# Rework of background modulation loads, weight hi/lo splitting through an accumulating DMA, and a new place for the last feed-forward group of layer 0

A Trainium2 kernel in Tile, reviewed for correctness before it was run.

## The reference

~~~python
import math
import jax, jax.numpy as jnp
from jax import lax
import numpy as np
D_MODEL = 1024
BATCH = 1
SEQ = 512
DEPTH = 2
DEC_BATCH = 1
DEC_SEQ = 512
PAST_LEN = 128
N_MIXERS = 2
N_RET_LAYERS = (DEPTH + 1) // 2
N_ATT_LAYERS = DEPTH // 2
GRID_W = 64
ROPE_THETA = 10000.0
EPS = 1e-6
RET_HEADS = 4
RET_DK = D_MODEL // RET_HEADS
RET_DV = 2 * D_MODEL // RET_HEADS
RET_CHUNK = 128
RET_IN = 2 * RET_HEADS * RET_DK + 2 * RET_HEADS * RET_DV
ATT_HD = 128
ATT_Q_HEADS = D_MODEL // ATT_HD
ATT_KV_HEADS = 2
ATT_GROUP = ATT_Q_HEADS // ATT_KV_HEADS
ATT_IN = (ATT_Q_HEADS + 2 * ATT_KV_HEADS) * ATT_HD
ATT_BLOCK = 128
D_FF = 4 * D_MODEL
kernel_name = 'hybrid_retention_gqa_adaln_encoder'
def rmsnorm(x, g):
    xf = x.astype(jnp.float32)
    y = xf * lax.rsqrt(jnp.mean(xf * xf, axis=-1, keepdims=True) + EPS)
    return (y * g.astype(jnp.float32)).astype(x.dtype)
def axial_rope_tables(n_tokens, head_dim):
    rows = n_tokens // GRID_W
    row = jnp.repeat(jnp.arange(rows, dtype=jnp.float32), GRID_W)
    col = jnp.tile(jnp.arange(GRID_W, dtype=jnp.float32), rows)
    nf = head_dim // 4
    inv = ROPE_THETA ** (-jnp.arange(nf, dtype=jnp.float32) / nf)
    ar = row[:, None] * inv[None, :]
    ac = col[:, None] * inv[None, :]
    return (jnp.cos(ar), jnp.sin(ar), jnp.cos(ac), jnp.sin(ac))
def _rot(seg, cos, sin):
    a, b = jnp.split(seg, 2, axis=-1)
    cos = cos[:, None, :]
    sin = sin[:, None, :]
    return jnp.concatenate([a * cos - b * sin, a * sin + b * cos], axis=-1)
def apply_axial_rope(x, tables):
    cos_r, sin_r, cos_c, sin_c = tables
    xf = x.astype(jnp.float32)
    half = xf.shape[-1] // 2
    return jnp.concatenate([_rot(xf[..., :half], cos_r, sin_r),
                            _rot(xf[..., half:], cos_c, sin_c)], axis=-1)
def adaln(c, w, b):
    mod = jax.nn.silu(c.astype(jnp.float32)) @ w.astype(jnp.float32) + b.astype(jnp.float32)
    return [m[:, None, :] for m in jnp.split(mod, 6, axis=-1)]
def retention(h, w_in, decay_logit, w_out, rope):
    b, n, _ = h.shape
    f32 = jnp.float32
    proj = h @ w_in
    q, k, v, g = jnp.split(proj, [RET_HEADS * RET_DK, 2 * RET_HEADS * RET_DK,
                                  2 * RET_HEADS * RET_DK + RET_HEADS * RET_DV], axis=-1)
    q = apply_axial_rope(q.reshape(b, n, RET_HEADS, RET_DK), rope) * (RET_DK ** -0.5)
    k = apply_axial_rope(k.reshape(b, n, RET_HEADS, RET_DK), rope)
    v = v.reshape(b, n, RET_HEADS, RET_DV).astype(f32)
    nc = n // RET_CHUNK
    def to_chunks(t):
        return t.reshape(b, nc, RET_CHUNK, RET_HEADS, t.shape[-1]).transpose(1, 0, 3, 2, 4)
    qc, kc, vc = to_chunks(q), to_chunks(k), to_chunks(v)
    log_g = -jax.nn.softplus(-decay_logit.astype(f32))
    lf, lb = log_g[0], log_g[1]
    idx = jnp.arange(RET_CHUNK, dtype=f32)
    diff = idx[:, None] - idx[None, :]
    d_fwd = jnp.where(diff >= 0, jnp.exp(lf[:, None, None] * jnp.maximum(diff, 0.0)), 0.0)
    d_bwd = jnp.where(diff < 0, jnp.exp(lb[:, None, None] * jnp.maximum(-diff, 0.0)), 0.0)
    scores = jnp.einsum('nbhjd,nbhld->nbhjl', qc, kc) * (d_fwd + d_bwd)
    inner = jnp.einsum('nbhjl,nbhle->nbhje', scores, vc)
    qdec_f = jnp.exp(lf[:, None] * (idx + 1.0))[:, :, None]
    kdec_f = jnp.exp(lf[:, None] * (RET_CHUNK - 1.0 - idx))[:, :, None]
    cdec_f = jnp.exp(lf * RET_CHUNK)[:, None, None]
    qdec_b = jnp.exp(lb[:, None] * (RET_CHUNK - idx))[:, :, None]
    kdec_b = jnp.exp(lb[:, None] * idx)[:, :, None]
    cdec_b = jnp.exp(lb * RET_CHUNK)[:, None, None]
    def fwd_step(state, xs):
        qi, ki, vi = xs
        out = jnp.einsum('bhjd,bhde->bhje', qi * qdec_f, state)
        state = state * cdec_f + jnp.einsum('bhld,bhle->bhde', ki * kdec_f, vi)
        return state, out
    def bwd_step(state, xs):
        qi, ki, vi = xs
        out = jnp.einsum('bhjd,bhde->bhje', qi * qdec_b, state)
        state = state * cdec_b + jnp.einsum('bhld,bhle->bhde', ki * kdec_b, vi)
        return state, out
    state0 = jnp.zeros((b, RET_HEADS, RET_DK, RET_DV), f32)
    _, cross_f = lax.scan(fwd_step, state0, (qc, kc, vc))
    _, cross_b = lax.scan(bwd_step, state0, (qc, kc, vc), reverse=True)
    y = (inner + cross_f + cross_b).transpose(1, 0, 3, 2, 4).reshape(b, n, RET_HEADS, RET_DV)
    mu = jnp.mean(y, axis=-1, keepdims=True)
    var = jnp.mean(jnp.square(y - mu), axis=-1, keepdims=True)
    y = (y - mu) * lax.rsqrt(var + EPS)
    y = y.reshape(b, n, RET_HEADS * RET_DV) * jax.nn.silu(g.astype(f32))
    return y.astype(h.dtype) @ w_out
def attention(h, w_in, q_gain, k_gain, w_out, rope):
    b, n, _ = h.shape
    proj = h @ w_in
    q, k, v = jnp.split(proj, [ATT_Q_HEADS * ATT_HD, (ATT_Q_HEADS + ATT_KV_HEADS) * ATT_HD], axis=-1)
    q = apply_axial_rope(rmsnorm(q.reshape(b, n, ATT_Q_HEADS, ATT_HD), q_gain), rope) * (ATT_HD ** -0.5)
    k = apply_axial_rope(rmsnorm(k.reshape(b, n, ATT_KV_HEADS, ATT_HD), k_gain), rope)
    v = v.reshape(b, n, ATT_KV_HEADS, ATT_HD)
    qb_all = q.reshape(b, n // ATT_BLOCK, ATT_BLOCK, ATT_KV_HEADS, ATT_GROUP, ATT_HD).swapaxes(0, 1)
    def block(qb):
        s = jnp.einsum('bqhgd,bkhd->bhgqk', qb, k)
        p = jax.nn.softmax(s.astype(jnp.float32), axis=-1)
        return jnp.einsum('bhgqk,bkhd->bqhgd', p.astype(v.dtype), v)
    o = lax.map(block, qb_all)
    o = o.swapaxes(0, 1).reshape(b, n, ATT_Q_HEADS * ATT_HD)
    return o.astype(h.dtype) @ w_out
def mlp(h, w1, w2):
    return jnp.square(jax.nn.relu(h @ w1)) @ w2
def trunk(x, c, mod_w, mod_b, norm1_g, norm2_g, ret_w_in, ret_decay, ret_w_out,
          att_w_in, att_q_gain, att_k_gain, att_w_out, mlp_w1, mlp_w2, final_g):
    n = x.shape[1]
    rope_ret = axial_rope_tables(n, RET_DK)
    rope_att = axial_rope_tables(n, ATT_HD)
    for i in range(DEPTH):
        sh1, sc1, g1, sh2, sc2, g2 = adaln(c, mod_w[i], mod_b[i])
        h = (rmsnorm(x, norm1_g[i]) * (1.0 + sc1) + sh1).astype(x.dtype)
        j = i // N_MIXERS
        if i % N_MIXERS == 0:
            m = retention(h, ret_w_in[j], ret_decay[j], ret_w_out[j], rope_ret)
        else:
            m = attention(h, att_w_in[j], att_q_gain[j], att_k_gain[j], att_w_out[j], rope_att)
        x = (x + g1 * m).astype(x.dtype)
        h = (rmsnorm(x, norm2_g[i]) * (1.0 + sc2) + sh2).astype(x.dtype)
        x = (x + g2 * mlp(h, mlp_w1[i], mlp_w2[i])).astype(x.dtype)
    return rmsnorm(x, final_g)
def setup_inputs(seed: int = 0) -> dict:
    key = jax.random.key(seed)
    ks = jax.random.split(key, 18)
    f32 = jnp.float32
    def nrm(k, shape, fan_in):
        return jax.random.normal(k, shape, f32) * (fan_in ** -0.5)
    gam_f = 1.0 - 2.0 ** (-5.0 - np.arange(RET_HEADS))
    gam = np.stack([gam_f, gam_f[::-1]])
    base = jnp.asarray(np.log(gam / (1.0 - gam)), f32)
    ret_decay = base[None] + 0.1 * jax.random.normal(ks[9], (N_RET_LAYERS, 2, RET_HEADS), f32)
    return {
        'x_prompt': jax.random.normal(ks[0], (BATCH, SEQ, D_MODEL), f32),
        'x_sample': jax.random.normal(ks[1], (DEC_BATCH, DEC_SEQ, D_MODEL), f32),
        'c_prompt': jax.random.normal(ks[2], (BATCH, D_MODEL), f32),
        'c_sample': jax.random.normal(ks[3], (DEC_BATCH, D_MODEL), f32),
        'mod_w': nrm(ks[4], (DEPTH, D_MODEL, 6 * D_MODEL), D_MODEL),
        'mod_b': 0.02 * jax.random.normal(ks[5], (DEPTH, 6 * D_MODEL), f32),
        'norm1_g': 1.0 + 0.05 * jax.random.normal(ks[6], (DEPTH, D_MODEL), f32),
        'norm2_g': 1.0 + 0.05 * jax.random.normal(ks[7], (DEPTH, D_MODEL), f32),
        'ret_w_in': nrm(ks[8], (N_RET_LAYERS, D_MODEL, RET_IN), D_MODEL),
        'ret_decay': ret_decay,
        'ret_w_out': nrm(ks[10], (N_RET_LAYERS, RET_HEADS * RET_DV, D_MODEL), RET_HEADS * RET_DV),
        'att_w_in': nrm(ks[11], (N_ATT_LAYERS, D_MODEL, ATT_IN), D_MODEL),
        'att_q_gain': 1.0 + 0.05 * jax.random.normal(ks[12], (N_ATT_LAYERS, ATT_HD), f32),
        'att_k_gain': 1.0 + 0.05 * jax.random.normal(ks[13], (N_ATT_LAYERS, ATT_HD), f32),
        'att_w_out': nrm(ks[14], (N_ATT_LAYERS, ATT_Q_HEADS * ATT_HD, D_MODEL), ATT_Q_HEADS * ATT_HD),
        'mlp_w1': nrm(ks[15], (DEPTH, D_MODEL, D_FF), D_MODEL),
        'mlp_w2': nrm(ks[16], (DEPTH, D_FF, D_MODEL), D_FF),
        'final_g': 1.0 + 0.05 * jax.random.normal(ks[17], (D_MODEL,), f32),
    }
def reference(x_prompt, x_sample, c_prompt, c_sample, mod_w, mod_b, norm1_g, norm2_g,
              ret_w_in, ret_decay, ret_w_out, att_w_in, att_q_gain, att_k_gain, att_w_out,
              mlp_w1, mlp_w2, final_g):
    y_prompt = trunk(x_prompt, c_prompt, mod_w, mod_b, norm1_g, norm2_g, ret_w_in, ret_decay,
                     ret_w_out, att_w_in, att_q_gain, att_k_gain, att_w_out, mlp_w1, mlp_w2, final_g)
    y_sample = trunk(x_sample, c_sample, mod_w, mod_b, norm1_g, norm2_g, ret_w_in, ret_decay,
                     ret_w_out, att_w_in, att_q_gain, att_k_gain, att_w_out, mlp_w1, mlp_w2, final_g)
    return (y_prompt, y_sample)
_drawn_inputs = setup_inputs
def setup_inputs(seed=0):
    import zlib
    import numpy as np
    out = dict(_drawn_inputs(seed))
    spreads = {}
    factors = {'att_q_gain': 8.0, 'att_k_gain': 8.0}
    for name, (base, spread) in spreads.items():
        noise = np.random.default_rng([zlib.crc32(name.encode()), seed]).standard_normal(out[name].shape)
        drawn = base * np.exp(spread * noise) if base else spread * noise
        out[name] = __import__('jax').numpy.asarray(drawn.astype(out[name].dtype))
    for name, factor in factors.items():
        out[name] = (out[name] * factor).astype(out[name].dtype)
    return out
~~~

## The kernel before

This version passed the check below.

Parts that the change does not touch are left out, as marked.

~~~python
from contextlib import ExitStack, contextmanager
import concourse.bass as bass
import concourse.tile as tile
from concourse import mybir
from concourse._compat import with_exitstack
F32 = mybir.dt.float32
F32R = mybir.dt.float32r
BF16 = mybir.dt.bfloat16
I32 = mybir.dt.int32
AF = mybir.ActivationFunctionType
ALU = mybir.AluOpType
AX = mybir.AxisListType
P = 128
T = 512
KD = 8
EPS = 1e-6
ORDER_FIRST = "q0 q1 z0 q2 z1 z2 q3 z3"
ORDER = "g1 g2 g3 q0 z0 q1 z1 q2 z2 z3 q3"
PACE = 0.55
PACE_LAST = 1.0
SQ_W = 8
SQ_RAW = 3
SQ_SUM = 4
SQ_F = 15
HEADS_FIRST = 30
@with_exitstack
def kernel_body(
    ctx: ExitStack,
    tc: tile.TileContext,
    xs,
    cs,
    modw,
    modb,
    n1g,
    n2g,
    fg,
    wq0,
    wri,
    rdec,
    wro,
    wai,
    qgain,
    kgain,
    wao,
# ... lines 45 to 51 left out
):
# ... lines 53 to 58 left out
    strict = [True]
    def ld(dst, src):
        ins = nc.sync.dma_start(dst, src)
        if strict[0]:
            tc.keep_in_program_order(ins)
        ld.last = ins
    const = ctx.enter_context(tc.tile_pool(name="const", bufs=1))
    rp = ctx.enter_context(tc.tile_pool(name="rp", bufs=48))
    fp = ctx.enter_context(tc.tile_pool(name="fp", bufs=12))
    pp = ctx.enter_context(tc.tile_pool(name="pp", bufs=8))
    sm = ctx.enter_context(tc.tile_pool(name="sm", bufs=6))
    line = sm.tile([P, 48], F32, name="line", bufs=1)
    nc.vector.memset(line, 0.0)
    mixer = ExitStack()
    def mixer_pools(**kw):
        return [mixer.enter_context(tc.tile_pool(name=n, bufs=b, **kw)) for n, b in (("xfp", 3), ("wp", 4), ("rawp", 2))]
    xfp, wp, rawp = mixer_pools()
    dp = mixer.enter_context(tc.tile_pool(name="dp", bufs=1))
    psa = ctx.enter_context(tc.tile_pool(name="psa", bufs=4, space=bass.MemoryType.PSUM))
    dram = ctx.enter_context(tc.tile_pool(name="dram", bufs=1, space=bass.MemoryType.DRAM))
    def rtile():
        return rp.tile([P, T], F32R, tag="r", name="r")
    def sftile():
        return rp.tile([P, T], F32, tag="r", name="rs")
    def ftile():
        return fp.tile([P, T], F32, tag="f", name="f")
    def r2tile():
        return r2p.tile([P, T], F32R, tag="r2", name="r2")
    def f2tile():
        return f2p.tile([P, T], F32, tag="f2", name="f2")
    ps = {}
    @contextmanager
    def banks_of(**tags):
        with ExitStack() as st:
            for t, n in tags.items():
                ps[t] = st.enter_context(tc.tile_pool(name="ps" + t, bufs=n, space=bass.MemoryType.PSUM))
# ... lines 95 to 97 left out
    def bank(t):
        return ps[t].tile([P, T], F32, tag=t, name="p" + t)
    def mbank():
        return bank("m") if "m" in ps else abank()
    def ptile():
        return pp.tile([P, T], F32, tag="p", name="p")
    def xtile():
        return xfp.tile([P, T], F32, tag="x", name="xf")
    def abank():
        return psa.tile([P, T], F32, tag="a", name="pa")
    def small(w):
        return sm.tile([P, w], F32, tag=f"s{w}", name=f"s{w}")
    dec = const.tile([P, 8], F32)
    lg = const.tile([P, 8], F32)
    nc.scalar.dma_start(dec, rdec.to_broadcast([P, 8]))
    ident = const.tile([P, P], F32)
    ones = const.tile([P, P], F32)
    nc.vector.memset(ones, 1.0)
    mhalf = const.tile([P, 16], F32)
    nc.vector.memset(mhalf, -0.5)
    mb_sb = const.tile([P, 96], F32)
    gn_sb = const.tile([P, 5, KD], F32)
    bg, loaded = [], []
    pace = [0.0, 0.0]
    def bg_dot():
        if loaded:
            f, hv = loaded.pop()
            f(hv)
    def bg_load():
        if bg:
            f, g = bg.pop(0)
            loaded.append((g, f()))
    def tick(ins):
        pace[1] += pace[0]
        if pace[1] >= 1.0:
            with tc.issue_after(ins.ins):
                bg_dot()
            bg_load()
            pace[1] -= 1.0
    def flush():
        while bg or loaded:
            bg_dot()
            bg_load()
    sq = {}
    def rawtile():
        return sq["p"].tile([P, 1024], F32, tag="raw", name="rawq", bufs=SQ_RAW)
    def wtile():
        return sq["p"].tile([P, T], F32R, tag="w", name="wh", bufs=SQ_W)
    def sumtile():
        return sq["s"].tile([P, T], F32, tag="sum", name="sum")
    def sqtile():
        return sq["f"].tile([P, T], F32R, tag="sf", name="sf")
    def wk(w, k):
        if isinstance(w, list):
            w, k = w[k // 4], k % 4
        return tuple(z[:, k * P:(k + 1) * P] for z in w)
    def piece(src, alloc=None):
        if sq:
            raw = rawtile()
            ld(raw, src)
            return [split(raw[:, t * T:(t + 1) * T], alloc or wtile) for t in range(2)]
        hi, lo, ins = load_piece(src)
        tick(ins)
        return hi, lo
    def load_piece(src):
        raw = rawp.tile([P, 1024], F32, tag="raw", name="raw")
        ld(raw, src)
        hi = wp.tile([P, 1024], F32R, tag="whi", name="whi")
        lo = wp.tile([P, 1024], F32R, tag="wlo", name="wlo")
        act(hi, raw, AF.Copy)
        ins = tt(lo, raw, hi.bitcast(F32), ALU.subtract)
        return hi, lo, ins
    def piece2(src, pages):
        if not pages:
            hi, lo = piece(src)
            return [(hi[:, t * T:(t + 1) * T], lo[:, t * T:(t + 1) * T]) for t in range(2)]
        raw = rawp.tile([P, 1024], F32, tag="raw", name="raw")
        ld(raw, src)
        return [split(raw[:, t * T:(t + 1) * T]) for t in range(2)]
    def mm3(ps, a, b, first, last):
        mm(ps, a[0], b[0], start=first, stop=False)
        mm(ps, a[0], b[1], start=False, stop=False)
        return mm(ps, a[1], b[0], start=False, stop=last)
    def split(src_f32, alloc=None):
        alloc = alloc or rtile
        hi, lo = alloc(), alloc()
        split.last = act(hi, src_f32, AF.Copy)
        split.dve = tt(lo, src_f32, hi.bitcast(F32), ALU.subtract)
        return hi, lo
    def rsqrt_small(v, w, pool=False):
        y = small(w)
        if pool:
            rsqrt_small.last = nc.gpsimd.tensor_tensor(y, v, mhalf[:, 0:w], ALU.pow)
            return y
        a, b = small(w), small(w)
# ... lines 193 to 200 left out
        return y
    def fetch(src, alloc=xtile, eng=nc.gpsimd):
        t = alloc()
        eng.dma_start(t, src)
        return t
    class Stats:
# ... lines 207 to 229 left out
        def spread(self, dg, sb=False):
            bc = mbank()
            mm(bc, ones, dg, start=True, stop=True)
            if not sb:
                return bc
            bs = ftile()
            act(bs, bc, AF.Copy)
            return bs
    def modulate(x, s, b, bc):
# ... lines 239 to 241 left out
        act(hi, u, AF.Identity, bias=b)
        modulate.last = stt(lo, u, b, hi.bitcast(F32), ALU.add, ALU.subtract)
        return hi, lo
    def modulate_pool(x, s, b, bc):
        u, full, hi, lo = ftile(), ftile(), rtile(), rtile()
        nc.gpsimd.tensor_tensor(u, x, bc, ALU.mult)
        act(hi, u, AF.Identity, bias=b, scale=s)
        act(full, u, AF.Identity, bias=b, scale=s)
        tt(lo, full, hi.bitcast(F32), ALU.subtract)
        return hi, lo
    def stats_of(tiles):
# ... lines 253 to 256 left out
    def modulate_keep(x, s, b, bc, dst):
# ... lines 258 to 260 left out
        act(full, u, AF.Identity, bias=b)
        tt(lo, full, hi.bitcast(F32), ALU.subtract)
        nc.gpsimd.dma_start(dst, full)
        return hi, lo
    class Norm:
# ... lines 266 to 272 left out
        def m(self, n=KD):
            for k in range(len(self.h), min(KD, len(self.h) + n)):
                a = (self.tiles(k), self.s[:, k:k + 1], self.b[:, k:k + 1], self.bc)
                if self.keep is not None:
                    self.h.append(modulate_keep(*a, self.keep[k]))
                    continue
                f = modulate_pool if k in self.pool else modulate
                self.h.append(f(*a))
        def steps(self, per=2):
# ... lines 282 to 284 left out
            yield
            while len(self.h) < KD:
                self.m(per)
                yield
# ... lines 289 to 291 left out
    def cond(s):
        halves = []
        for hf in range(2):
            c = f2tile()
            th = f2tile()
            ld(c, cs[s:s + 1, hf * T:(hf + 1) * T].to_broadcast([P, T]))
            act(th, c, AF.Tanh, scale=0.5)
            stt(c, th, 1.0, c, ALU.add, ALU.mult)
            halves.append(c)
        return halves
    def cond_row(s):
        halves = []
        for hf in range(2):
            c, th = sftile(), sftile()
            ld(c[0:1, :], cs[s:s + 1, hf * T:(hf + 1) * T])
            act(th[0:1, :], c[0:1, :], AF.Tanh, scale=0.5)
            stt(c[0:1, :], th[0:1, :], 1.0, c[0:1, :], ALU.add, ALU.mult)
            ps = abank()
            mm(ps, ones[0:1, :], c[0:1, :], start=True, stop=True)
            w = f2tile()
            act(w, ps, AF.Copy)
            halves.append(w)
        return halves
    modc = {}
    gain_of = {(0, 1): 0, (1, 1): 1, (0, 4): 2, (1, 4): 3}
    def dot(a, w, cb, k):
        for hf in range(2):
            junk = sm.tile([P, T], BF16, tag="junk", name="junk", bufs=1)
            stt(junk, w[hf], 0.5, cb[hf], ALU.mult, ALU.mult, accum_out=a[:, 2 * k + hf:2 * k + hf + 1])
    def mod_cols(a, layer, ch, s, k0, k1):
        col = modc[layer, ch, s]
        av = a.rearrange("p (k t) -> p k t", t=2)
        c0 = layer * 48 + ch * KD
        c = col[:, k0:k1]
        tt(c, av[:, k0:k1, 0], mb_sb[:, c0 + k0:c0 + k1], ALU.add)
        tt(c, c, av[:, k0:k1, 1], ALU.add)
        gi = gain_of.get((layer, ch))
        if gi is not None:
            stt(c, c, 1.0, gn_sb[:, gi, k0:k1], ALU.add, ALU.mult)
    def new_col(layer, ch, s):
        modc[layer, ch, s] = const.tile([P, KD], F32, name=f"mc{layer}_{ch}_{s}")
    def mod_chunk(cb, layer, ch, seqs=(0, 1), alt=False):
        accs = {s: small(2 * KD) for s in seqs}
        for s in seqs:
            new_col(layer, ch, s)
        def load(k):
            get = xtile if alt and k % 2 else f2tile
            hv = [get(), get()]
            for hf in range(2):
                nc.gpsimd.dma_start(hv[hf], modw[layer, ch * KD + k][:, hf * T:(hf + 1) * T])
            return hv
        def step(k, hv):
            for s in seqs:
                dot(accs[s], hv, cb[s], k)
            if k == KD - 1:
                for s in seqs:
                    mod_cols(accs[s], layer, ch, s, 0, KD)
        for k in range(KD):
            bg.append((lambda k=k: load(k), lambda hv, k=k: step(k, hv)))
    def decay_logs():
        gs, gt = nc.gpsimd.tensor_scalar, nc.gpsimd.tensor_tensor
        a, u, w = small(8), small(8), small(8)
        gs(a, dec, -1.0, 0.0, ALU.mult, ALU.add)
        tt(a, a, dec, ALU.max)
        act(u, a, AF.Exp, scale=-1.0)
        gs(w, u, 2.0, 0.0, ALU.add, ALU.add)
        nc.vector.reciprocal(w, w)
        gt(u, u, w, ALU.mult)
        gt(w, u, u, ALU.mult)
        nc.vector.memset(a, 1.0 / 23)
        for n in range(10, -1, -1):
            gt(a, a, w, ALU.mult)
            gs(a, a, 1.0, 1.0 / (2 * n + 1), ALU.mult, ALU.add)
        gt(a, a, u, ALU.mult)
        r = small(8)
        ts(r, dec, -1.0, 0.0, ALU.mult, ALU.max)
        gs(a, a, -2.0, 0.0, ALU.mult, ALU.add)
        gt(lg, a, r, ALU.subtract)
    strip_pool = [None]
    def decay_strip(h, alloc=None):
        get = ld if alloc else nc.gpsimd.dma_start
        alloc = alloc or ftile
        d = dp.tile([P, 896], F32, tag="d", name="dstrip")
        for hf in range(2):
# ... lines 376 to 378 left out
            get(b[:, 0:448], posneg[1][:, sl])
            nc.gpsimd.tensor_scalar(a[:, 0:448], a[:, 0:448], lg[:, h:h + 1], 0.0, ALU.mult, ALU.add)
            nc.gpsimd.tensor_scalar(b[:, 0:448], b[:, 0:448], lg[:, 4 + h:5 + h], 0.0, ALU.mult, ALU.add)
            strip_pool[0] = nc.gpsimd.tensor_tensor(d[:, sl], a[:, 0:448], b[:, 0:448], ALU.add)
            act(d[:, sl], d[:, sl], AF.Exp)
        return d
    class Ret:
        def __init__(self, s, x, h):
            self.s, self.x, self.h = s, x, h
        def rope(self, a, b):
            t1, t2 = ftile(), ftile()
            tt(t1, a, rope_c, ALU.mult)
            tt(t2, b, rope_s, ALU.mult)
            tt(t1, t1, t2, ALU.subtract)
            ra = split(t1)
            t3, t4 = ftile(), ftile()
# ... lines 395 to 445 left out
        def g_ev(self, e, ps):
            if e == 0:
                self.g2 = []
            g2 = ftile()
            act(g2, ps, AF.Tanh, scale=0.5)
            stt(g2, g2, 1.0, ps, ALU.add, ALU.mult)
            self.g2.append(g2)
# ... lines 453 to 455 left out
        def y(self, n):
# ... lines 457 to 474 left out
            for j in range(4):
                t = ftile()
                act(t, banks[j], AF.Identity, bias=nb[:, j:j + 1], scale=r[:, j:j + 1])
                self.t.append(t)
        def tz(self, es):
# ... lines 480 to 502 left out
    class Mlp:
# ... lines 504 to 542 left out
        def group(self, g):
# ... lines 544 to 548 left out
            for i in range(4):
                w = self.w2(g, i)
                for s in range(2):
                    self.down(w, i, s)
        def ups(self, g, s, fs):
            if fs[0] == 0:
                self.hh[s] = []
            for f in fs:
                self.up(self.w1(g, f), s)
        def downs(self, g, s, after=None):
            for i in range(4):
                self.down(self.w2(g, i), i, s, after)
                yield
    def product(ps, w, form, first):
        n = len(form)
        for k in range(n):
# ... lines 565 to 569 left out
    def seven(load1, load2, form, done):
# ... lines 571 to 574 left out
        A = abank()
# ... lines 576 to 580 left out
        B = mbank()
# ... lines 582 to 594 left out
        Y = mbank()
# ... lines 596 to 609 left out
    def in_turn(units, after):
        units = list(units)
        def go(n, *js):
            for j in js:
                if 0 <= n < len(units):
                    run(units[n], 1)
                    after(n, j)
        for n in range(len(units) + 1):
            go(n, 1, 2)
            go(n - 1, 4)
# ... lines 620 to 622 left out
    def combine(b11, b12, b21, b22, get, over=False):
        t1, t2 = get(), get()
        t3, t4 = (b12, b21) if over else (get(), get())
        tt(t1, b11, b12, ALU.subtract)
        stt(t2, t1, -1.0, b22, ALU.mult, ALU.subtract)
        tt(t3, b22, b12, ALU.subtract)
        stt(t4, t2, -1.0, b21, ALU.mult, ALU.subtract)
        return {5: t1, 6: t2, 7: t3, 4: t4}
    class Wide:
# ... lines 632 to 635 left out
        def h_forms(self, k):
            m = self.m
            if k == 0:
                self.f = {i: [] for i in (1, 2, 3, 4, 5, 6, 7)}
            for i, t in combine(*self.b.pop(0), ftile, True).items():
                self.f[i].append(split(t, self.place(i, k)))
            self.f[1].append(m.h[0][k])
            self.f[2].append(m.h[0][k + 4])
            self.f[3].append(m.h[1][k + 4])
        def up(self, f0, f1, n, whole):
            m, out = self.m, self.hhpark[n]
            u = {}
            def put(i, t):
                nc.gpsimd.dma_start(out[i - 1], t)
            def done(i, ps):
                if i == 1:
                    u[1] = ftile()
                    act(u[1], ps, AF.Copy)
                elif i == 2:
                    tt(u[1], ps, u[1], ALU.add)
# ... lines 656 to 660 left out
                elif i == 6:
                    u[2] = ftile()
                    act(u[2], ps, AF.Copy)
                elif i == 5:
                    u[5] = ps
                elif i == 7:
                    c = ftile()
                    act(c, ps, AF.Copy)
                    tt(c, u[5], c, ALU.add)
                    b = ptile()
# ... lines 671 to 673 left out
                elif i == 4:
                    r, b = ftile(), ptile()
                    act(r, ps, AF.Relu, scale=-1.0)
                    act(b, r, AF.Square)
                    u[21] = b
                    put(2, b)
                else:
                    tt(u[2], ps, u[2], ALU.add)
                    b = ptile()
                    stt(b, u[2], 0.0, u[2], ALU.max, ALU.mult)
                    if not whole:
                        put(4, b)
                        return
                    for i, t in combine(u[11], b, u[21], u[22], ftile).items():
                        put(i, t)
            L = m.L
            return seven(lambda t: ld(t, w1[L, f0]), lambda t: ld(t, w1[L, f1]),
                         lambda i: self.f[i], done)
        def fetch_form(self, src, j):
            tiles = []
            for k in range(4):
                hi, lo = self.place(j, k)(), self.place(j, k)()
                nc.gpsimd.dma_start(lo.bitcast(F32), src(k))
                tiles.append((hi, lo))
            def cut():
                for hi, lo in tiles:
                    raw = lo.bitcast(F32)
                    act(hi, raw, AF.Copy)
                    tt(lo, raw, hi.bitcast(F32), ALU.subtract)
            return tiles, cut
        def down(self, c, g, i):
            m = self.m
            L = m.L
            def form(j):
                return self.forms[c][j]
            def add(ps, s, t, neg):
                o = 2 * i + t
                x, gate = m.x[s][o], (self.neg if neg else lambda s: modc[L, 5, s])(s)
                stt(x, ps, gate[:, o:o + 1], x, ALU.mult, ALU.add)
            def done(j, ps):
                if j in (1, 2):
                    add(ps, 0, 0, False)
                elif j in (6, 3):
                    add(ps, 1, 0, False)
                elif j in (7, 5):
                    add(ps, 1, 1, True)
                else:
                    add(ps, 0, 1, True)
            def load(t):
                return lambda r: ld(r.rearrange("p (g c) -> p g c", g=2),
                                    w2[L, g:g + 2, i][:, :, t * T:(t + 1) * T].rearrange("g p c -> p g c"))
            return seven(load(0), load(1), form, done)
        def neg(self, s):
            return self.ng[s]
        def negate(self):
            self.ng = []
            for s in range(2):
                t = const.tile([P, KD], F32, name=f"ng{self.m.L}_{s}")
                ts(t, modc[self.m.L, 5, s], -1.0, None, ALU.mult)
                self.ng.append(t)
    def wide_mlp(wide, m):
        pairs = [(8 * c + k + 4, 8 * c + k + 8) for c in range(3) for k in range(4)] + [(28, 29), (30, 31)]
        units = [wide.up(f0, f1, n, n < 12) for n, (f0, f1) in enumerate(pairs)]
        first = len(units)
        units += [wide.down(c, 1 + 2 * c, i) for c in range(3) for i in range(4)]
        wide.forms = [{}, {}, {}]
        late = []
        m.x, m.hh = [[], []], [[], []]
        def fetch_x(i):
            for s, alloc in ((0, ftile), (1, ptile)):
                m.x[s] += [fetch(park[s][2 * i + t], alloc) for t in range(2)]
        def after(n, j):
            for e in late:
                e[0] -= 1
            if late and late[0][0] <= 0:
                late.pop(0)[1]()
            if n == first - 1 and j == 6:
                fetch_x(0)
            if n == first and j == 5:
                fetch_x(1)
            if first < n < first + 3 and j == 1:
                fetch_x(n - first + 1)
            c, i = divmod(n - first + 1, 4)
            if i or not 0 <= c < 4:
                return
            if c < 3:
                wide.forms[c][j], cut = wide.fetch_form(lambda k: wide.hhpark[4 * c + k][j - 1], j)
            elif j < 3:
                s = j - 1
                m.hh[s], cut = wide.fetch_form(
                    lambda k: wide.hhpark[12 + k // 2][(0, 3, 1, 2)[2 * (k % 2) + s]], 1)
            else:
                return
            late.append([3, cut])
        in_turn(units, after)
        while late:
            late.pop(0)[1]()
    wide_pools = ExitStack()
    def wide_stage(m, st1):
        mixer.close()
        sq["f"] = wide_pools.enter_context(tc.tile_pool(name="sf", bufs=SQ_F, reuse_waits="tile"))
        sq["s"] = wide_pools.enter_context(tc.tile_pool(name="su", bufs=SQ_SUM, reuse_waits="tile"))
        sq["p"] = wide_pools.enter_context(tc.tile_pool(name="sq", bufs=1, reuse_waits="tile"))
        nm = Norm(st1, lambda k: m.x[1][k], modc[m.L, 4, 1], modc[m.L, 3, 1], True, keep=hparks[m.L][1])
        m.h[1] = nm.h
        wide = Wide(m, hparks[m.L], hhparks[m.L], lambda i, k: sqtile if i == 6 or (i == 5 and k < 3) else rtile)
        wide.negate()
        d = m.downs(0, 0, lambda o: nc.gpsimd.dma_start(park[0][o], m.x[0][o]))
        run(d, 1)
        nm.a()
# ... lines 784 to 789 left out
        wide.h_fetch(0)
        m.ups(0, 1, [0])
        wide.h_fetch(1)
        m.ups(0, 1, [1])
        wide.h_forms(0)
        m.ups(0, 1, [2])
        wide.h_fetch(2)
        m.ups(0, 1, [3])
        wide.h_forms(1)
        d = m.downs(0, 1, lambda o: nc.gpsimd.dma_start(park[1][o], m.x[1][o]))
        run(d, 1)
        wide.h_fetch(3)
# ... lines 802 to 806 left out
    def attn_tables():
# ... lines 808 to 811 left out
        for i, gain in enumerate((qgain, kgain)):
            gb = sm.tile([P, P], F32, tag="gb", name="gb", bufs=1)
# ... lines 814 to 816 left out
            else:
                c2, s2 = ct, st_
            v4 = lambda t: t.rearrange("p (j d) -> p j d", d=P)
            tt(v4(c2), v4(ct), gb.unsqueeze(1).to_broadcast([P, 4, P]), ALU.mult)
            for lo in (0, 64):
# ... lines 822 to 826 left out
    class Att:
# ... lines 828 to 830 left out
        def proj(self, c):
# ... lines 832 to 845 left out
            ssq = small(n)
            raw = []
            for j in range(4):
                t = ftile()
                act(t, banks[j], AF.Copy)
                raw.append(t)
            for j in range(4):
                sq = ftile()
                for i in range(nh):
                    act(sq[:, i * P:(i + 1) * P], raw[j][:, i * P:(i + 1) * P], AF.Square,
                        accum_out=ssq[:, j * nh + i:j * nh + i + 1])
            v = small(n)
            ts(v, ssq, 1.0 / P, EPS, ALU.mult, ALU.add)
            r = rsqrt_small(v, n)
            ct, st_ = self.tabs[1 if c == 2 else 0]
            q3 = lambda t: t[:, 0:nw].rearrange("p (h d) -> p h d", d=P)
            if c == 2:
                self.v = []
                for jj in range(2):
                    hi, lo = rtile(), rtile()
                    for t in range(2):
                        src = raw[2 * jj + t][:, 256:512]
                        dst = slice(t * 256, (t + 1) * 256)
                        act(hi[:, dst], src, AF.Copy)
                        tt(lo[:, dst], src, hi[:, dst].bitcast(F32), ALU.subtract)
                    self.v.append((hi, lo))
            else:
                rq = const.tile([P, n], F32, name=f"rq{self.s}_{c}")
# ... lines 874 to 877 left out
            for j in range(4):
                if j == 2:
                    yield
                qn, t1 = raw[j], ftile()
                if c == 2:
                    rb = r[:, j * nh:(j + 1) * nh].unsqueeze(2).to_broadcast([P, nh, P])
# ... lines 884 to 938 left out
        def heads(self):
            with tc.high_priority(HEADS_FIRST):
                self.soft(0)
            for n in range(8):
# ... lines 943 to 948 left out
                yield
        def out(self, src, dst, st):
            g1 = modc[1, 2, self.s]
            for o in range(KD):
# ... lines 953 to 975 left out
    hparks = [[dram.tile([KD, P, T], F32, name=f"hpark{L}_{i}") for i in range(2)] for L in range(2)]
    hhparks = [[dram.tile([7, P, T], F32, name=f"hhpark{L}_{i}") for i in range(14)] for L in range(2)]
    park = [dram.tile([KD, P, T], F32, name=f"park{i}") for i in range(4)]
    f2_ctx = tc.tile_pool(name="f2p", bufs=8)
    f2p = f2_ctx.__enter__()
    x0 = [ptile() for _ in range(KD)]
    cb = [cond_row(0), None]
    for k in range(KD):
        ld(x0[k], xs[0][k])
    ld(ident, ident_d)
    r = Ret(0, x0, [])
    ma = {ch: small(2 * KD) for ch in (0, 1)}
    for ch in (0, 1):
        new_col(0, ch, 0)
    mw = {}
    def mods_load(*ks):
        for k in ks:
            for ch in (1, 0):
                mw[k, ch] = [sftile(), sftile()]
                for hf in range(2):
                    ld(mw[k, ch][hf], modw[0, ch * KD + k][:, hf * T:(hf + 1) * T])
    def mods_dots(k):
        for ch in (1, 0):
            dot(ma[ch], mw.pop((k, ch)), cb[0], k)
        for ch in (1, 0):
            mod_cols(ma[ch], 0, ch, 0, k, k + 1)
    st0 = stats_of(x0)
    mods_load(0)
# ... lines 1004 to 1010 left out
    for i in range(4):
        for t in range(2):
            k = 2 * i + t
            sc, sh = modc[0, 1, 0][:, k:k + 1], modc[0, 0, 0][:, k:k + 1]
            if t == 0 and i:
                wq = piece2(wq0[i], i == 3)
                wv = piece2(wri[0, 4 + i], i == 3)
                if i < 3:
                    mods_load(k + 2, k + 3)
            if k == 0:
                r.h.append(modulate(x0[k], sc, sh, bc))
                bs = ftile()
                act(bs, bc, AF.Copy)
                mods_dots(1)
                wv = piece2(wri[0, 4], False)
                mods_load(2, 3)
            else:
                xb, full = sftile(), sftile()
                if k <= 3:
                    nc.gpsimd.tensor_tensor(xb, x0[k], bs, ALU.mult)
                else:
                    tt(xb, x0[k], bs, ALU.mult)
                hi, lo = rtile(), rtile()
                act(hi, xb, AF.Identity, bias=sh, scale=sc)
                act(full, xb, AF.Identity, bias=sh, scale=sc)
                modulate.last = tt(lo, full, hi.bitcast(F32), ALU.subtract)
                r.h.append((hi, lo))
            if k < KD - 2:
                with tc.issue_after(modulate.last.ins):
                    mods_dots(k + 2)
            if k == 7:
                with tc.issue_after(st0.rs.ins):
                    decay_logs()
            if k == KD - 1:
# ... lines 1045 to 1064 left out
    r.g_ev(2, g2)
    with tc.issue_after(split.dve.ins), tc.issue_after(first_ld.ins):
        cb[1] = cond(1)
    mod_chunk(cb, 0, 2, (0,), True)
    pace[0] = 1.0
    mlps = [Mlp(0), Mlp(1)]
    m = mlps[0]
    for step in range(8):
        s, n = divmod(step, 4)
        nm = None
        r.scores(n, strip)
        if step == 3:
            with tc.issue_after(first_pool.ins):
                s1 = stats_of(fetch(xs[1][k]) for k in range(KD))
            nm = Norm(s1, lambda k: fetch(xs[1][k]),
                      modc[0, 1, 1], modc[0, 0, 1], True)
            r1 = Ret(1, None, nm.h)
        if step == 7:
            nm = Norm(stats_of(fetch(park[0][k]) for k in range(KD)), lambda k: fetch(park[0][k]),
                      modc[0, 4, 0], modc[0, 3, 0], True, keep=hparks[0][0])
            m.h[0] = nm.h
        if step > 0:
            r.v(n)
        if nm is not None:
            nm.a()
        r.g(n, [0] if step else [3])
        if nm is not None:
            nm.c()
        r.y(n)
        if nm is not None:
            nm.m()
        if step < 7:
            strip = decay_strip((n + 1) % 4)
        if step == 7:
            r.g(n, [1, 2, 3])
        if step < 7:
            nxt = r1 if step == 3 else r
            n1 = (n + 1) % 4
            for t in (ORDER if step else ORDER_FIRST).split():
                i = int(t[1])
                if t[0] == "q":
                    nxt.qk(n1, i)
                elif t[0] == "z":
                    r.tz([i])
                else:
                    r.g(n, [i])
            if step == 0:
                flush()
                mod_chunk(cb, 0, 1, (1,))
                mod_chunk(cb, 0, 0, (1,))
                pace[0] = PACE
            if step == 2:
                flush()
                mod_chunk(cb, 0, 2, (1,))
                for ch in (4, 3, 5):
                    mod_chunk(cb, 0, ch)
                for ch in (1, 0, 2, 3, 4, 5):
                    mod_chunk(cb, 1, ch)
                pace[0] = PACE_LAST
            if step == 3:
                while len(bg) > 71 or (loaded and len(bg) == 72):
                    bg_dot()
                    bg_load()
            if step == 6:
                while len(bg) > 47 or (loaded and len(bg) == 48):
                    bg_dot()
                    bg_load()
            if step == 3:
                r.out(n, lambda o: nc.gpsimd.dma_start(park[0][o], x0[o]))
                r1.x = [fetch(xs[1][k], ptile) for k in range(KD)]
                r = r1
            else:
                r.out(n)
        else:
            m.x[1] = r.x
            m.ups(0, 0, [0])
            r.tz([0, 1])
            m.ups(0, 0, [1])
            r.tz([2, 3])
            m.ups(0, 0, [2])
            st1 = Stats()
            r.out(n, lambda o: st1.add(r.x[o]))
            with tc.issue_after(r.last.ins):
                m.x[0] = [fetch(park[0][k], ftile, nc.scalar) for k in range(KD)]
            m.ups(0, 0, [3])
            flush()
    f2_ctx.__exit__(None, None, None)
    wide_stage(m, st1)
    st = [Stats(), Stats()]
    def parker(s):
        def after(o):
            st[s].add(m.x[s][o])
            nc.gpsimd.dma_start(park[s][o], m.x[s][o])
        return after
    run(m.downs(7, 0, parker(0)))
    nm = Norm(st[0], lambda k: m.x[0][k], modc[1, 1, 0], modc[1, 0, 0], True)
    d = m.downs(7, 1, parker(1))
    run(d, 1)
    nm.a()
    run(d, 1)
    nm.c()
    nm.m(4)
    run(d, 1)
    nm.m()
    run(d)
    wide_pools.close()
    sq.clear()
    xfp, wp, rawp = mixer_pools(reuse_waits="tile")
    r2p = mixer.enter_context(tc.tile_pool(name="r2p", bufs=8, reuse_waits="tile"))
    psm_ctx.__exit__(None, None, None)
    pst_ctx = banks_of(s=2, t=2)
    pst_ctx.__enter__()
    tabs = attn_tables()
    a0 = Att(0, nm.h, tabs)
    nm1 = Norm(st[1], lambda k: fetch(park[1][k]), modc[1, 1, 1], modc[1, 0, 1], True)
    a1 = Att(1, nm1.h, tabs)
    p2, p0, p1 = a0.proj(2), a0.proj(0), a0.proj(1)
    q2, q0, q1 = a1.proj(2), a1.proj(0), a1.proj(1)
    def part(g, n):
        for _ in range(n):
            run(g, 1)
            yield
    def zipped(g, h):
        for _ in range(3):
            run(h, 1)
            yield
            run(g, 1)
            yield
        run(g)
        run(h, 1)
        yield
    run(p2, 4)
    run(zipped(p2, p0))
    run(zipped(p0, p1))
    def fill():
        yield from p1
        yield from nm1.steps(4)
        yield from part(q2, 4)
        yield from zipped(q2, q0)
    f = fill()
    weave(a0.heads(), f)
    run(f)
    m = mlps[1]
    st = [Stats(), Stats()]
    with tc.issue_after(a0.last.ins):
        run(q0)
    o0 = a0.out(park[0], park[2], st[0])
    run(q1, 4)
    run(o0, 1)
    run(q1, 1)
    run(o0, 1)
    run(q1)
    nm = Norm(st[0], lambda k: fetch(park[2][k]), modc[1, 4, 0], modc[1, 3, 0], True, keep=hparks[1][0])
    m.h[0] = nm.h
    def fill():
        yield from o0
        yield from nm.steps(4)
        for f in range(4):
            m.ups(0, 0, [f])
            yield
    f = fill()
    weave(a1.heads(), f)
    run(f)
    run(a1.out(park[1], park[3], st[1]))
    with tc.issue_after(a1.last.ins):
        m.x[0] = [fetch(park[2][k], ftile) for k in range(KD)]
        m.x[1] = [fetch(park[3][k], ptile) for k in range(KD)]
    pst_ctx.__exit__(None, None, None)
    psm_ctx = banks_of(m=4)
# ... lines 1234 to 1242 left out
    st = [Stats(), Stats()]
    run(m.downs(7, 0, lambda o: st[0].add(m.x[0][o])))
    f = finish(0, st[0])
    ws = [m.w2(7, i, rtile) for i in range(4)]
    lead = [f]
    x, g2 = m.x[1], modc[1, 5, 1]
    def last_downs(b0, b1, prev=None):
        hs, nb = slice(b0 * P, b1 * P), b1 - b0
        H = nb * P
        acc = ftile()
        vs = [mbank() for _ in range(nb)]
        for o in range(KD):
# ... lines 1255 to 1261 left out
            if 0 < o < KD - 1:
                tt(acc[:, 0:H], acc[:, 0:H], sq[:, 0:H], ALU.add)
            if o == KD - 2 or o == KD - 1:
                src = acc if o == KD - 2 else sq
                for b in range(nb):
                    mm(vs[b][:, 0:1], src[:, b * P:(b + 1) * P], ones[:, 0:1],
                       start=o == KD - 2, stop=o == KD - 1)
            if prev and o >= 2:
                run(prev, 1)
            if lead and o in (2, 4):
                run(lead[0], 1)
        if prev:
# ... lines 1274 to 1282 left out
    def last_out(hs, dg):
        bc = mbank()
        H = hs.stop - hs.start
# ... lines 1286 to 1291 left out
    a = last_downs(0, 2)
    run(lead.pop())
    b = last_downs(2, 4, last_out(*a))
    run(last_out(*b))
    wide_pools.close()
    psm_ctx.__exit__(None, None, None)
def _rope_consts():
    import numpy as np
    row = np.repeat(np.arange(8, dtype=np.float32), 64)
    col = np.tile(np.arange(64, dtype=np.float32), 8)
# ... lines 1302 to 1313 left out
def _layout(inp):
    import numpy as np
    A = {k: np.asarray(v) for k, v in inp.items()}
# ... lines 1317 to 1365 left out
def kernel(**inputs):
# ... lines 1367 to 1373 left out
    for name, a in _layout(inputs).items():
        a = _np.ascontiguousarray(a)
        arrays[f"in_{name}_dram"] = a
        args.append(nc.dram_tensor(f"in_{name}_dram", a.shape, _mybir.dt.from_np(a.dtype), kind="ExternalInput").ap())
    out = nc.dram_tensor("out_0_dram", (2, 8, 128, 512), F32, kind="ExternalOutput").ap()
# ... lines 1379 to 1385 left out
~~~

## The change

The change takes work off the vector engine and fills gaps in the schedule. The low half of each weight split in `load_piece` is now built by a scaled scalar-engine copy followed by an accumulating DMA of the same weights. The background modulation queue may hold one load in each of two pools, and from the flush in step 0 on it is filled once and is drained at a single pace. In layer 0 the eighth feed-forward group leaves the Strassen-style wide stage: its up-projections overlap the next norm, and its down-projections for the second sequence are streamed under the first attention heads.

~~~diff
--- before.py
+++ after.py
@@ -15,10 +15,9 @@
 KD = 8
 EPS = 1e-6
 ORDER_FIRST = "q0 q1 z0 q2 z1 z2 q3 z3"
 ORDER = "g1 g2 g3 q0 z0 q1 z1 q2 z2 z3 q3"
-PACE = 0.55
-PACE_LAST = 1.0
+PACE = 0.88
 SQ_W = 8
 SQ_RAW = 3
 SQ_SUM = 4
 SQ_F = 15
@@ -120,25 +119,27 @@
     bg, loaded = [], []
     pace = [0.0, 0.0]
     def bg_dot():
         if loaded:
-            f, hv = loaded.pop()
+            f, hv, _ = loaded.pop(0)
             f(hv)
     def bg_load():
-        if bg:
-            f, g = bg.pop(0)
-            loaded.append((g, f()))
+        while bg and (not loaded or (len(loaded) == 1 and loaded[0][2] != bg[0][2])):
+            f, g, home = bg.pop(0)
+            loaded.append((g, f(), home))
+    def bg_until(n):
+        while len(bg) + len(loaded) > n:
+            bg_dot()
+            bg_load()
     def tick(ins):
         pace[1] += pace[0]
         if pace[1] >= 1.0:
             with tc.issue_after(ins.ins):
                 bg_dot()
             bg_load()
             pace[1] -= 1.0
     def flush():
-        while bg or loaded:
-            bg_dot()
-            bg_load()
+        bg_until(0)
     sq = {}
     def rawtile():
         return sq["p"].tile([P, 1024], F32, tag="raw", name="rawq", bufs=SQ_RAW)
     def wtile():
@@ -164,9 +165,10 @@
         ld(raw, src)
         hi = wp.tile([P, 1024], F32R, tag="whi", name="whi")
         lo = wp.tile([P, 1024], F32R, tag="wlo", name="wlo")
         act(hi, raw, AF.Copy)
-        ins = tt(lo, raw, hi.bitcast(F32), ALU.subtract)
+        ins = act(lo, raw, AF.Copy, scale=-1.0)
+        nc.gpsimd.dma_start(lo, src, accum_op=ALU.add)
         return hi, lo, ins
     def piece2(src, pages):
         if not pages:
             hi, lo = piece(src)
@@ -346,9 +348,9 @@
             if k == KD - 1:
                 for s in seqs:
                     mod_cols(accs[s], layer, ch, s, 0, KD)
         for k in range(KD):
-            bg.append((lambda k=k: load(k), lambda hv, k=k: step(k, hv)))
+            bg.append((lambda k=k: load(k), lambda hv, k=k: step(k, hv), alt and k % 2))
     def decay_logs():
         gs, gt = nc.gpsimd.tensor_scalar, nc.gpsimd.tensor_tensor
         a, u, w = small(8), small(8), small(8)
         gs(a, dec, -1.0, 0.0, ALU.mult, ALU.add)
@@ -731,9 +733,11 @@
                 t = const.tile([P, KD], F32, name=f"ng{self.m.L}_{s}")
                 ts(t, modc[self.m.L, 5, s], -1.0, None, ALU.mult)
                 self.ng.append(t)
     def wide_mlp(wide, m):
-        pairs = [(8 * c + k + 4, 8 * c + k + 8) for c in range(3) for k in range(4)] + [(28, 29), (30, 31)]
+        pairs = [(8 * c + k + 4, 8 * c + k + 8) for c in range(3) for k in range(4)]
+        if m.L:
+            pairs += [(28, 29), (30, 31)]
         units = [wide.up(f0, f1, n, n < 12) for n, (f0, f1) in enumerate(pairs)]
         first = len(units)
         units += [wide.down(c, 1 + 2 * c, i) for c in range(3) for i in range(4)]
         wide.forms = [{}, {}, {}]
@@ -753,9 +757,12 @@
                 fetch_x(1)
             if first < n < first + 3 and j == 1:
                 fetch_x(n - first + 1)
             c, i = divmod(n - first + 1, 4)
-            if i or not 0 <= c < 4:
+            if j == 3 and n >= first + 8 and m.L == 0:
+                for o in (2 * (n - first - 8), 2 * (n - first - 8) + 1):
+                    nc.gpsimd.dma_start(park[1][o], m.x[1][o])
+            if i or not 0 <= c < 3 + m.L:
                 return
             if c < 3:
                 wide.forms[c][j], cut = wide.fetch_form(lambda k: wide.hhpark[4 * c + k][j - 1], j)
             elif j < 3:
@@ -1111,25 +1118,20 @@
             if step == 0:
                 flush()
                 mod_chunk(cb, 0, 1, (1,))
                 mod_chunk(cb, 0, 0, (1,))
-                pace[0] = PACE
-            if step == 2:
-                flush()
                 mod_chunk(cb, 0, 2, (1,))
                 for ch in (4, 3, 5):
                     mod_chunk(cb, 0, ch)
                 for ch in (1, 0, 2, 3, 4, 5):
-                    mod_chunk(cb, 1, ch)
-                pace[0] = PACE_LAST
+                    mod_chunk(cb, 1, ch, alt=ch < 4)
+                pace[0] = PACE
+            if step == 2:
+                bg_until(80)
             if step == 3:
-                while len(bg) > 71 or (loaded and len(bg) == 72):
-                    bg_dot()
-                    bg_load()
+                bg_until(72)
             if step == 6:
-                while len(bg) > 47 or (loaded and len(bg) == 48):
-                    bg_dot()
-                    bg_load()
+                bg_until(48)
             if step == 3:
                 r.out(n, lambda o: nc.gpsimd.dma_start(park[0][o], x0[o]))
                 r1.x = [fetch(xs[1][k], ptile) for k in range(KD)]
                 r = r1
@@ -1155,19 +1157,19 @@
         def after(o):
             st[s].add(m.x[s][o])
             nc.gpsimd.dma_start(park[s][o], m.x[s][o])
         return after
+    m.ups(7, 0, [0, 1, 2, 3])
     run(m.downs(7, 0, parker(0)))
     nm = Norm(st[0], lambda k: m.x[0][k], modc[1, 1, 0], modc[1, 0, 0], True)
-    d = m.downs(7, 1, parker(1))
-    run(d, 1)
+    m.ups(7, 1, [0])
     nm.a()
-    run(d, 1)
+    m.ups(7, 1, [1])
     nm.c()
+    m.ups(7, 1, [2])
     nm.m(4)
-    run(d, 1)
+    m.ups(7, 1, [3])
     nm.m()
-    run(d)
     wide_pools.close()
     sq.clear()
     xfp, wp, rawp = mixer_pools(reuse_waits="tile")
     r2p = mixer.enter_context(tc.tile_pool(name="r2p", bufs=8, reuse_waits="tile"))
@@ -1196,8 +1198,14 @@
     run(p2, 4)
     run(zipped(p2, p0))
     run(zipped(p0, p1))
     def fill():
+        ds = m.downs_stream(7, 1, park[1], st[1])
+        for i in range(4):
+            run(ds, 1)
+            yield
+            run(p1, 1)
+        run(ds)
         yield from p1
         yield from nm1.steps(4)
         yield from part(q2, 4)
         yield from zipped(q2, q0)
~~~

## The check

The check is the build for the chip, then a run in the instruction-level simulator with its race detector on. The run must end, and the outputs must be finite and agree with the reference within bounds. The ways it can end:

A. it passes
B. a data race: two accesses to the same memory (SBUF, PSUM or DRAM) that nothing orders, a PSUM bank conflict among them
C. a semaphore race: a wait that different increments can meet, or an increment or clear that is not ordered with a wait and can change what the wait sees
D. deadlock or hang: instructions wait on each other for ever, whether the build finds the cycle, the simulator stops, or the run times out
E. NaN or inf turns up in an output or on the way
F. wrong values: finite, but they differ from the reference by more than the check allows
G. a read of memory that was never written or still holds another tile's data, or an access out of bounds
H. the build refuses the kernel: no space, an operand or instruction that the hardware rules do not allow, or a check of the builder such as low-precision accumulation
I. the chip stops the program with an error

## The review, before the run

**Background queue: safe.**
- `home` is `alt and k % 2`, so it is False, 0 or 1, and False equals 0. At most one f2 load and one x load are pending.
- `f2p` has 8 slots. `cb` holds 4 and a load takes 2.
- `xfp` has 3 slots. A pending alt load takes 2, which leaves one for `fetch`. The visible users of `fetch` consume one tile at a time.
- After step 0 the queue holds 3·8 + 3·8 + 6·8 = 96 items. `bg_until(80)`, `(72)` and `(48)` complete the step-3 norm columns, `modc[0,2,1]` and the layer-0 chunks 4, 3, 5 before use. `flush()` precedes the close of `f2p`.
- `tick` now receives a scalar-engine instruction, so `issue_after` no longer constrains the vector dots. That affects pacing only.

**`load_piece`: probably safe.**
- `act(lo, raw, AF.Copy, scale=-1.0)` rounds to f32r and gives `-hi`. The DMA adds `src`, which leaves `raw - hi` as before.
- Tile orders ACT write, DMA and matmul read, because all three touch `lo`.
- The DMA is issued from GpSimd. The Trainium skill, "DMA: Bandwidth & Descriptors", requires that for accumulate, and also for cast, which an f32r destination always implies. Whether the builder accepts both in one transfer is not shown.

**Parking `x[1]` in layer 0: plausible.** For n = 20..23 the indices `2 * (n - first - 8)` and the next cover o = 0..7. Form 3 appears to be a unit's last product, since in `up` it needs the results of 7 and 4.

**`downs_stream`:** no visible code defines it. It must sit in the omitted part of `Mlp`, otherwise tracing stops there.

**Lifetime of `m.h` in layer 0: least trusted.**

Before, groups 1 to 7 were all projected up inside `wide_mlp`, so `m.h` was dead by the time the last of the down forms arrived. Now `if m.L:` drops (28,29),(30,31) for layer 0. `m.ups(7, 0, [0, 1, 2, 3])` and `m.ups(7, 1, [0])` through `[3]` run after `wide_stage`. In the visible code `ups` passes no activations, so `up` must read `self.h[s]`, the tiles made by `modulate_keep`. No visible line reloads `m.h` from `hparks`, although the data is there. `wide_mlp` resets only `m.x, m.hh`.

All 2·8 pairs, 32 tiles of tag "r", must therefore stay live through the wide stage. `rp` has `bufs=48`.

Count while the up forms are built:
- `place` sends form 6 and form 5 for k<3 to `sf`: 8 + 6 = 14 tiles, of 15 slots.
- Forms 4 and 7 and form 5 at k=3 stay in "r": 8 + 8 + 2 = 18.
- 32 + 18 = 50, over 48, before any `hh` tile.
- Previously `m.h[1][0..3]` (8 tiles) died after `m.ups(0, 1, [3])`, giving 42.

Count in the down stage:
- `forms[c][j]` for j=1..7 holds 4·2 tiles each, 56 in all.
- 14 go to `sf` and 42 to "r".
- 42 + 32 = 74, over 48.

The scheduler cannot escape by running group 7 early. Its `hh` outputs would normally be "r" tiles too, and tiles of one tag take slots in code order, so they queue behind the form tiles that have no slot. Its weight loads and `w` tiles also come later in order. The form write waits for an `m.h` slot, that slot waits for `ups(7)`, and `ups(7)` waits behind the form write. The slot allocator should report this cycle at build time.

Layer 1 keeps the old structure: with `3 + m.L` = 4 it still fetches `hh` for group 7, so its budget is unchanged.

The main way out would be a reload of `m.h` hidden in omitted lines. The earlier version had no use for one.

Races, semaphores and NaN look unlikely, since Tile generates the waits and no new tile is read before it is written.

Chances: A 10%, B 2%, C 1%, D 68%, E 1%, F 4%, G 2%, H 11%, I 1%.

Forecast: D.

## The result

The version deadlocked.

~~~text
DeadlockException: Deadlock detected!
Tile gb_13894 (needed by I-13895, InstDMACopy from kernel.py::821) is waiting for a slot of tag 'gb' (without tag= or offset=, a tile's tag is its name) of pool 'sm' (bufs=1); all of that tag's slots are held by gb_13887.
Tile r_9174 (needed by I-9176, InstActivation from kernel.py::186) is waiting for a slot of tag 'r' (without tag= or offset=, a tile's tag is its name) of pool 'rp' (bufs=48); all of that tag's slots are held by r_7908, r_7909, r_7919, r_7920, r_7930, r_7931, r_7941, r_7942, r_7952, r_7953, r_7963, r_7964, r_7974, r_7975, r_7985, r_7986, r_8660, r_8661, r_8669, r_8670, r_8678, r_8679, r_8687, r_8688, r_8736, r_8737, r_8745, r_8746, r_8754, r_8755, r_8763, r_8764, r_8924, r_8925, r_8928, r_8929, r_9038, r_9039, r_9042, r_9043, r_9108, r_9109, r_9112, r_9113, r_9162, r_9163, r_9170, r_9171.
Tile sum_9598 (needed by I-9621, InstTensorTensor from kernel.py::594) is waiting for a slot of tag 'sum' (without tag= or offset=, a tile's tag is its name) of pool 'su' (bufs=4); all of that tag's slots are held by sum_9436, sum_9596, sum_9597, sum_9599.
Tile rawq_9693 (needed by I-9695, InstDMACopy from kernel.py::60) is waiting for a slot of tag 'raw' of pool 'sq' (bufs=3); all of that tag's slots are held by rawq_9530, rawq_9531, rawq_9692.
Tile wh_9622 (needed by I-9624, InstActivation from kernel.py::186) is waiting for a slot of tag 'w' of pool 'sq' (bufs=8); all of that tag's slots are held by wh_9413, wh_9414, wh_9508, wh_9509, wh_9575, wh_9576, wh_9602, wh_9603.
If the tiles on a line above must be live at the same time, raise bufs= for their tag or give some of them another tag.
  line 1387, in kernel: with _tile.TileContext(nc) as tc:
~~~

## The repair

A later version passed the same check. Against the failing version:

~~~diff
--- before.py
+++ after.py
@@ -728,21 +728,19 @@
         def neg(self, s):
             return self.ng[s]
         def negate(self):
             self.ng = []
             for s in range(2):
                 t = const.tile([P, KD], F32, name=f"ng{self.m.L}_{s}")
                 ts(t, modc[self.m.L, 5, s], -1.0, None, ALU.mult)
                 self.ng.append(t)
     def wide_mlp(wide, m):
-        pairs = [(8 * c + k + 4, 8 * c + k + 8) for c in range(3) for k in range(4)]
-        if m.L:
-            pairs += [(28, 29), (30, 31)]
+        pairs = [(8 * c + k + 4, 8 * c + k + 8) for c in range(3) for k in range(4)] + [(28, 29), (30, 31)]
         units = [wide.up(f0, f1, n, n < 12) for n, (f0, f1) in enumerate(pairs)]
         first = len(units)
         units += [wide.down(c, 1 + 2 * c, i) for c in range(3) for i in range(4)]
         wide.forms = [{}, {}, {}]
         late = []
         m.x, m.hh = [[], []], [[], []]
         def fetch_x(i):
             for s, alloc in ((0, ftile), (1, ptile)):
                 m.x[s] += [fetch(park[s][2 * i + t], alloc) for t in range(2)]
@@ -752,22 +750,19 @@
             if late and late[0][0] <= 0:
                 late.pop(0)[1]()
             if n == first - 1 and j == 6:
                 fetch_x(0)
             if n == first and j == 5:
                 fetch_x(1)
             if first < n < first + 3 and j == 1:
                 fetch_x(n - first + 1)
             c, i = divmod(n - first + 1, 4)
-            if j == 3 and n >= first + 8 and m.L == 0:
-                for o in (2 * (n - first - 8), 2 * (n - first - 8) + 1):
-                    nc.gpsimd.dma_start(park[1][o], m.x[1][o])
-            if i or not 0 <= c < 3 + m.L:
+            if i or not 0 <= c < 4:
                 return
             if c < 3:
                 wide.forms[c][j], cut = wide.fetch_form(lambda k: wide.hhpark[4 * c + k][j - 1], j)
             elif j < 3:
                 s = j - 1
                 m.hh[s], cut = wide.fetch_form(
                     lambda k: wide.hhpark[12 + k // 2][(0, 3, 1, 2)[2 * (k % 2) + s]], 1)
             else:
                 return
@@ -1152,29 +1147,29 @@
             flush()
     f2_ctx.__exit__(None, None, None)
     wide_stage(m, st1)
     st = [Stats(), Stats()]
     def parker(s):
         def after(o):
             st[s].add(m.x[s][o])
             nc.gpsimd.dma_start(park[s][o], m.x[s][o])
         return after
-    m.ups(7, 0, [0, 1, 2, 3])
     run(m.downs(7, 0, parker(0)))
     nm = Norm(st[0], lambda k: m.x[0][k], modc[1, 1, 0], modc[1, 0, 0], True)
-    m.ups(7, 1, [0])
+    d = m.downs(7, 1, parker(1))
+    run(d, 1)
     nm.a()
-    m.ups(7, 1, [1])
+    run(d, 1)
     nm.c()
-    m.ups(7, 1, [2])
     nm.m(4)
-    m.ups(7, 1, [3])
+    run(d, 1)
     nm.m()
+    run(d)
     wide_pools.close()
     sq.clear()
     xfp, wp, rawp = mixer_pools(reuse_waits="tile")
     r2p = mixer.enter_context(tc.tile_pool(name="r2p", bufs=8, reuse_waits="tile"))
     psm_ctx.__exit__(None, None, None)
     pst_ctx = banks_of(s=2, t=2)
     pst_ctx.__enter__()
     tabs = attn_tables()
     a0 = Att(0, nm.h, tabs)
@@ -1193,26 +1188,25 @@
             run(g, 1)
             yield
         run(g)
         run(h, 1)
         yield
     run(p2, 4)
     run(zipped(p2, p0))
     run(zipped(p0, p1))
     def fill():
-        ds = m.downs_stream(7, 1, park[1], st[1])
+        h1 = nm1.steps(4)
         for i in range(4):
-            run(ds, 1)
+            run(p1, 1)
+            run(h1, 1)
             yield
-            run(p1, 1)
-        run(ds)
-        yield from p1
-        yield from nm1.steps(4)
+        run(p1)
+        run(h1)
         yield from part(q2, 4)
         yield from zipped(q2, q0)
     f = fill()
     weave(a0.heads(), f)
     run(f)
     m = mlps[1]
     st = [Stats(), Stats()]
     with tc.issue_after(a0.last.ins):
         run(q0)
~~~

## Which parts matter

Each of these was run through the same check:

- only the part of the repair at lines 737 to 739 (from `pairs = [(8 * c + k + 4, 8 * c + k + 8) for c in range(3) for k in ran`) of the failing version: deadlocked, as before
- only the part of the repair at lines 761 to 764 (from `if j == 3 and n >= first + 8 and m.L == 0:`) of the failing version: deadlocked, as before
- only the part of the repair at lines 1161 to 1172 (from `m.ups(7, 0, [0, 1, 2, 3])`) of the failing version: was refused by the build ("IndexError: list index out of range /   line 1161, in kernel_body: run(m.downs(7, 0, parker(0))) /   line 973, in run: next(g)")
- the repair without its part at lines 737 to 739 (from `pairs = [(8 * c + k + 4, 8 * c + k + 8) for c in range(3) for k in ran`) of the failing version: produced NaN or inf ("NonfiniteError: hhpark0_12_124 has 65536 nan elements, 100%")
- the repair without its part at lines 761 to 764 (from `if j == 3 and n >= first + 8 and m.L == 0:`) of the failing version: was refused by the build ("IndexError: list index out of range /   line 1159, in kernel_body: run(m.downs(7, 0, parker(0))) /   line 971, in run: next(g)")
- the repair without its part at lines 1202 to 1209 (from `ds = m.downs_stream(7, 1, park[1], st[1])`) of the failing version: gave wrong values ("output 0 (1, 512, 1024): relative error 5.864e-06 (under 2e-2 is asked for); farthest at (0, 217, 51): 1.003346562385559 for 1.0032132863998413 / output 1 (1, 512, 1024): relative error 3.692e-01 (under 2e-2 is asked for); farthest at (0, 302, 215): 1.7941021919250488 for -1.7683037519454956")

## Why

**The fault.** Layer 0 now runs `m.ups(7, 0, [0, 1, 2, 3])` and `m.ups(7, 1, [0])` to `[3]` after `wide_stage(m, st1)`. These need the normalised activations `m.h`. Their 2 × 8 hi/lo pairs are 32 tiles of tag "r", and no visible line reloads them from `hparks`. All 32 must therefore outlive the wide stage, in a pool of 48.

**The count against the message.** The 48 holders fall into groups:
- r_7908 to r_7986: eight pairs, 16 tiles, which fits `m.h[0]`.
- r_8660 to r_8688 and r_8736 to r_8764: four pairs each, 16 tiles, which fits `m.h[1]`.
- r_8924 to r_9171: eight pairs, 16 tiles, the forms.

`combine` yields forms in the order 5, 6, 7, 4. `place` sends form 6, and form 5 for k < 3, to `sf`. Tag "r" thus receives forms 7 and 4 at k = 0, 1, 2, which is 12 tiles. At k = 3 it receives form 5 (r_9162, r_9163) and form 7 (r_9170, r_9171). That makes 16. The next tile, r_9174, is the hi half of form 4 at k = 3, written by `act(hi, src_f32, AF.Copy)` in `split`. It would be the 49th, and the full need is 32 + 18 = 50.

**The cycle.** In code order the holders are written first, then r_9174 is wanted inside `wide_stage`, and the last readers of all of them (the late `ups(7)` for `m.h`, the wide units for the forms) come after it. The waiter needs a slot that only those later readers free.

They cannot simply run early. Tiles of one tag are first written in code order, and the message shows tags `raw` and `w` already jammed at rawq_9693 and wh_9622. The group-7 weights presumably queue behind these, but `w1` is in left-out lines. The `sum` wait lies in the left-out part of `seven`. The `gb` wait comes from `attn_tables`, later in code, so it is a consequence.

**Before the change** group 7 was projected up by the units `(28, 29), (30, 31)`. The tiles of `m.h[1][0..3]` had their last reader in `m.ups(0, 1, [3])`, so the same point needed 50 − 8 = 42.

**What the runs decide.**
- Restoring only `pairs`, or only the fetch and parking lines in `after`, still deadlocked.
- Restoring only lines 1161 to 1172 stopped in tracing with `IndexError`. `m.hh` is reset to empty and layer 0 does not fetch it, so this run says nothing about slots.
- The repair without the `pairs` part passed scheduling and met NaN in `hhpark0_12_124`, which no unit writes any more.
- The repair without the `fill` part also passed scheduling. It gave wrong values in output 1, which fits the second sequence's group 7 being added twice.

Taken with the count above, these runs point to the removal of the late `ups(7)` as what ends the deadlock. The `pairs`, fetch and `fill` parts are needed so that group 7 is still computed once, parked and fetched. Together they cure the fault by putting the last readers of `m.h` back inside the wide stage.

The background queue, `PACE`, and the accumulating DMA in `load_piece` are untouched by the repair and play no part.

**Not settled.** Two more "r" slots would clear the named wait, but the down forms need 56 − 14 = 42 "r" tiles beside the 32, which is 74 (not run). Reloading `m.h` from `hparks` for group 7 is another possible way (not run). Whether the streamed `downs_stream` is right on its own was not tested: in the one run that executed it, `downs(7, 1, parker(1))` had already added the group.

## On a chip

The kernel is refused while its schedule is built, so no program reaches a chip. The shortage is real and not a quirk of the check: the code keeps 50 tiles live in a pool declared with `bufs=48`. This rests on the code and the tool message.

## The review in hindsight

The review was right, in cause and in letter. The deciding step was to ask which lines read `m.h` last and then to add: "32 + 18 = 50, over 48, before any `hh` tile." The message shows that sum, with 16 form tiles placed and the 17th refused. The comparison "giving 42" for the earlier version explained why the same code had passed.

One flaw is real but small. To show that group 7 could not run early, the review leaned first on `hh` outputs that "would normally be "r" tiles too", which no visible line proves. The weight tags were the better ground: `piece` takes `rawtile`, and `wtile` unless it is given another `alloc`, whenever `sq` is filled, with `SQ_RAW = 3` and `SQ_W = 8` slots, and the message shows both jammed. The review mentioned weights only as an afterthought.

Its remark that `downs_stream` must sit in left-out lines also held: the run reached scheduling, so the whole kernel was traced.

## What to carry to other kernels

When work is moved later past a stage, list the tiles it reads and add them to the peak count of every pool they live in across that stage. Here eight tiles that used to die early raised the need at one point from 42 to 50 in 48 slots. When such a move is undone, undo its producers, fetches and consumers together: partial reversals here gave an `IndexError`, NaN from an unwritten page, and wrong values. In a long deadlock message, start from the waiter earliest in code and match its holders by count to the tiles the code keeps alive.
